# A change to a kernel

A Trainium2 kernel in Tile for eight cores. Each change is traced through the code before it is run; then its result is given, and at the end why.

## The inputs

From the reference program:

~~~python
D_MODEL = 1024
BATCH = 1
SEQ = 256
DEPTH = 2
HEAD_DIM = 64
NORM_EPS = 1e-6
A_HEADS = 8
A_WIDTH = A_HEADS * HEAD_DIM
A_PATTERNS = ((128, 1), (512, 4), (2048, 16))
A_ROT_DIMS = HEAD_DIM // 4
A_ROPE_THETA = 500000.0
B_Q_HEADS = 8
B_KV_HEADS = 2
B_Q_WIDTH = B_Q_HEADS * HEAD_DIM
B_KV_WIDTH = B_KV_HEADS * HEAD_DIM
B_ROPE_THETA = 10000.0
GRID_W = 64
Q_BLOCK = 128
IN_SPLITS = (A_WIDTH, A_WIDTH, A_WIDTH, B_Q_WIDTH, B_KV_WIDTH, B_KV_WIDTH, D_MODEL, D_MODEL)
IN_COLS = sum(IN_SPLITS)
IN_OFFSETS = tuple(int(v) for v in np.cumsum(IN_SPLITS)[:-1])
N_EXPERTS = 32
N_GROUPS = 4
EXPERTS_PER_GROUP = N_EXPERTS // N_GROUPS
TOP_K = 2
D_FF_EXPERT = D_MODEL // 2
MOE_BLOCK = 256
kernel_name = "hybrid_dilated_gqa_grouped_moe_block"
_drawn_inputs = setup_float32
def setup_float32(seed: int = 0) -> dict:
    key = jax.random.key(0)
    ks = jax.random.split(key, 18)
    def nrm(k, shape, scale):
        return jax.random.normal(k, shape, jnp.float32) * scale
    return {
        "x": nrm(ks[0], (BATCH, SEQ, D_MODEL), 1.0),
        "c": nrm(ks[1], (BATCH, D_MODEL), 1.0),
        "w_ada": nrm(ks[2], (DEPTH, D_MODEL, 6 * D_MODEL), 0.5 * D_MODEL ** -0.5),
        "b_ada": nrm(ks[3], (DEPTH, 6 * D_MODEL), 0.02),
        "g_mix": 1.0 + nrm(ks[4], (DEPTH, D_MODEL), 0.02),
        "w_in": nrm(ks[5], (DEPTH, D_MODEL, IN_COLS), D_MODEL ** -0.5),
        "qn_a": 1.0 + nrm(ks[6], (DEPTH, HEAD_DIM), 0.02),
        "kn_a": 1.0 + nrm(ks[7], (DEPTH, HEAD_DIM), 0.02),
        "qn_b": 1.0 + nrm(ks[8], (DEPTH, HEAD_DIM), 0.02),
        "kn_b": 1.0 + nrm(ks[9], (DEPTH, HEAD_DIM), 0.02),
        "w_pa": nrm(ks[10], (DEPTH, A_WIDTH, D_MODEL), A_WIDTH ** -0.5),
        "w_pb": nrm(ks[11], (DEPTH, B_Q_WIDTH, D_MODEL), B_Q_WIDTH ** -0.5),
        "w_out": nrm(ks[12], (DEPTH, D_MODEL, D_MODEL), D_MODEL ** -0.5),
        "g_ffn": 1.0 + nrm(ks[13], (DEPTH, D_MODEL), 0.02),
        "w_router": nrm(ks[14], (D_MODEL, N_EXPERTS), D_MODEL ** -0.5),
        "w_gate": nrm(ks[15], (DEPTH, N_EXPERTS, D_MODEL, D_FF_EXPERT), D_MODEL ** -0.5),
        "w_up": nrm(ks[16], (DEPTH, N_EXPERTS, D_MODEL, D_FF_EXPERT), D_MODEL ** -0.5),
        "w_down": nrm(ks[17], (DEPTH, N_EXPERTS, D_FF_EXPERT, D_MODEL), D_FF_EXPERT ** -0.5),
    }
def setup_float32(seed=0):
    import zlib
    import numpy as np
    out = dict(_drawn_inputs(seed))
    spreads = {}
    factors = {'g_mix': 5.549, 'qn_a': 8.0, 'kn_a': 5.848, 'qn_b': 8.0, 'kn_b': 5.854}
    for name, (base, spread) in spreads.items():
        noise = np.random.default_rng([zlib.crc32(name.encode()), seed]).standard_normal(out[name].shape)
        drawn = base * np.exp(spread * noise) if base else spread * noise
        out[name] = jnp.asarray(drawn.astype(out[name].dtype))
    for name, factor in factors.items():
        out[name] = (out[name] * factor).astype(out[name].dtype)
    return out
def setup_inputs():
    return {k: jnp.asarray(v).astype(jnp.bfloat16) for k, v in setup_float32(0).items()}
~~~

## The kernel

This version passes the check below. Parts that the changes do not touch are left out, as marked.

~~~python
import numpy as np
from concourse import mybir, bass
ACT = mybir.ActivationFunctionType
OP = mybir.AluOpType
AX = mybir.AxisListType
BF = mybir.dt.bfloat16
F32 = mybir.dt.float32
I32 = mybir.dt.int32
G = [list(range(8))]
ALL = ("core_a", "core_b", "hbm")
CAP = 64
LIM = 64
# ... lines 13 to 28 left out
def _consts():
    C = np.ones((128, 256), np.float32)
    S = np.zeros((128, 256), np.float32)
    RT = np.zeros((128, 128), np.float32)
    t = np.arange(256)
    def rot(base, half, theta, pos):
        fr = np.float32(theta) ** (-np.arange(half, dtype=np.float32) / np.float32(half))
        ang = pos.astype(np.float32)[:, None] * fr
        c, s = np.cos(ang), np.sin(ang)
        for i in range(half):
            a, b = base + i, base + half + i
            C[a], C[b] = c[:, i], c[:, i]
            S[a], S[b] = -s[:, i], s[:, i]
            RT[a, b] = RT[b, a] = 1.0
    rot(0, 8, 500000.0, t)
    rot(64, 16, 10000.0, t // 64)
    rot(96, 16, 10000.0, t % 64)
    BO = np.zeros((128, 128), np.float32)
# ... lines 47 to 53 stand in the diff
        mult += ((t[:, None] % d) == (t[None] % d)) & (np.abs(t[:, None] // d - t[None] // d) <= r)
    lm = np.where(mult > 0, np.log(np.maximum(mult, 1)), -1e30).astype(np.float32)
    import ml_dtypes
    b = ml_dtypes.bfloat16
    hi = lm.astype(b)
    lo = np.where(mult > 0, lm - hi.astype(np.float32), 0).astype(b)
    def tokmajor(m):
        return m.reshape(2, 128, 256).transpose(1, 0, 2).reshape(128, 512)
    U = np.triu(np.ones((128, 128)), 1).astype(b)
    iota = np.arange(1, CAP + 1, dtype=np.float32)
    iota = np.tile(np.where(iota <= LIM, iota, -1000.0), (128, 1)).astype(b)
    cb = np.concatenate([np.eye(128).astype(b), tokmajor(hi), tokmajor(lo), U, np.ones((128, 128)).astype(b), iota], 1)
    return cf, cb
def kernel(tc, ins, outs):
    nc = tc.nc
    V, A, T, P, SY = nc.vector, nc.scalar, nc.tensor, nc.gpsimd, nc.sync
    cf_np, cb_np = _consts()
    cf_d = nc.inline_tensor(cf_np, "cst_f")
    cb_d = nc.inline_tensor(cb_np, "cst_b")
    pid = SY.partition_id()
    pidv = V.partition_id()
    pida = A.partition_id()
    with (
        tc.sbuf_pool(name="cst", bufs=1) as cst,
        tc.sbuf_pool(name="wk", bufs=1) as wk,
        tc.sbuf_pool(name="wp", bufs=1) as wp,
        tc.sbuf_pool(name="ew", bufs=12) as ew,
        tc.psum_pool(name="ps", bufs=1) as psp,
# ... lines 82 to 98 stand in the diff
            hist = []
            def wload(out, in_):
                i = SY.dma_start(out=out, in_=in_)
                if len(hist) >= DEPTH:
                    tc.add_manual_dep(i.ins, hist[-DEPTH].ins.name, mybir.DependencyInfo(mybir.DependencyClass.Sync, mybir.DependencyReason.DATA), reason="throttle")
                hist.append(i)
                return i
            wada0 = ew.tile([128, 8, 2, 128], BF, name="wada0", tag="w")
            for j in (1, 0):
                wload(wada0[:, :, j, :], ins["w_ada"][0].rearrange("(p k) n -> p k n", k=8)[:, :, bass.ds(pid * 128 + j * 1024, 128)])
            cin = cst.tile([128, 8], BF, name="cin")
            A.dma_start(out=cin[:], in_=ins["c"][0].rearrange("(p k) -> p k", k=8))
            xin = cst.tile([128, 2, 128], BF, name="xin")
            A.dma_start(out=xin[:], in_=ins["x"][0].rearrange("(t p) d -> p t d", p=128))
            cb = cst.tile([128, cb_np.shape[1]], BF, name="cb")
            A.dma_start(out=cb[:, 0:128], in_=cb_d[:, 0:128])
            vin = cst.tile([20, 128], BF, name="vin")
            P.dma_start(out=vin[12:14, :], in_=ins["g_mix"][:, :])
            P.dma_start(out=vin[14:16, :], in_=ins["g_ffn"][:, :])
            P.dma_start(out=vin[16:18, 0:64], in_=ins["qn_a"][:, :])
            P.dma_start(out=vin[16:18, 64:128], in_=ins["qn_b"][:, :])
            P.dma_start(out=vin[18:20, 0:64], in_=ins["kn_a"][:, :])
            P.dma_start(out=vin[18:20, 64:128], in_=ins["kn_b"][:, :])
            SY.dma_start(out=vin[0:12, :], in_=ins["b_ada"][:, :].rearrange("l (j n) -> (l j) n", n=1024)[:, bass.ds(pid * 128, 128)])
            cf = cst.tile([128, cf_np.shape[1]], F32, name="cf")
            win = {}
            def load_win(l, part):
# ... lines 126 to 128 left out
                src = ins["w_in"][l].rearrange("(r p) n -> p r n", p=128)
# ... lines 130 to 141 left out
            wpp, wo = {}, {}
            def load_wp(l):
                w = wp.tile([128, 8, 128], BF, name="wpp", tag="wpp", bufs=2)
# ... lines 145 to 147 left out
                w2 = wp.tile([128, 8, 128], BF, name="wo", tag="wo", bufs=2)
# ... lines 149 to 151 left out
            def load_exp(l, e):
# ... lines 153 to 156 left out
                for tl, nm in ((g, "w_gate"), (u, "w_up"), (d, "w_down")):
                    src = ins[nm][l, e].rearrange("(r p) n -> p r n", p=128)
# ... lines 159 to 162 left out
            def load_ada(l):
                n = 2 if l == 0 else 3
                lo = 2048 if l == 0 else 0
# ... lines 166 to 188 left out
            identb = cb[:, 0:128]
            LMh = cb[:, 128:640].rearrange("p (t k) -> p t k", t=2)
            LMl = cb[:, 640:1152].rearrange("p (t k) -> p t k", t=2)
            Utri = cb[:, 1152:1280]
            onesb = cb[:, 1280:1408]
            Ct, St = cf[:, 0:256], cf[:, 256:512]
            RT, BO, identf = cf[:, 512:640], cf[:, 640:768], cf[:, 768:896]
            iotaS = cb[:, 1408:1408 + CAP]
            eps = cst.tile([128, 1], F32, name="eps")
            V.memset(eps[:], 1e-6)
            one = cst.tile([128, 1], F32, name="one")
# ... lines 200 to 207 left out
            vec = cst.tile([128, 20], F32, name="vec")
# ... lines 209 to 223 left out
            mod = {0: {}, 1: {}}
# ... lines 225 to 233 left out
            def ada_part(l, bank):
                if l == 0:
                    condr[0] = silu_c(cinr[:], 1, "r")
                nch = 4 if l == 0 else 6
                pp = ps(bank, [128, nch, 8, 2])
                for j in range(nch):
                    for s_ in range(8):
                        col = j * 1024 + s_ * 128
                        T.matmul(pp[:, j, s_, :], wadaB[l][col // 2048][:, col % 2048:col % 2048 + 128], condr[0][:, 0, :], start=True, stop=True)
                q = wk.tile([128, 8, nch], F32, name="adaq%d" % l)
                V.tensor_copy(q[:].rearrange("p s j -> p j s"), pp[:, :, :, 0])
                V.tensor_tensor(q[:].rearrange("p s j -> p j s"), q[:].rearrange("p s j -> p j s"), pp[:, :, :, 1], OP.add)
                rq = wk.tile([128, 8, nch], F32, name="adar%d" % l)
                collective(rq[:], q[:], "R p S f -> S p R f", "rearrange")
                m = cst.tile([128, nch], F32, name="mod%d" % l)
                V.tensor_reduce(m[:], rq[:].rearrange("p r j -> p j r"), AX.X, OP.add)
                o = 2 if l == 0 else 0
                V.tensor_tensor(m[:], m[:], vec[:, 6 * l + o:6 * l + 6], OP.add)
                for j in range(nch):
                    mod[l][o + j] = m[:, j:j + 1]
            gs = {}
            def mkgs(l, which):
                src = vec[:, (12 if which == 1 else 14) + l:(12 if which == 1 else 14) + l + 1]
                sc = mod[l][1 if which == 1 else 4]
                g_ = cst.tile([128, 1], F32, name="gs%d%d" % (l, which))
                V.scalar_tensor_tensor(g_[:], sc, 1.0, src, OP.add, OP.mult)
                gs[l, which] = g_[:]
            mkgs(0, 1)
            diag, wrs, shr, qcol = {}, {}, {}, {}
            wrf = cst.tile([128, 32], F32, name="wrf")
            V.tensor_copy(wrf[:], wrb[:])
            def prep(l):
                mkgs(l, 2)
                r = cst.tile([128, 160], F32, name="diag%d" % l)
                V.tensor_scalar(r[:, 0:128], identf, gs[l, 2], None, OP.mult)
                V.tensor_scalar(r[:, 128:160], wrf[:], gs[l, 2], None, OP.mult)
                diag[l] = r
                pr = ps(3, [128, 32])
                T.matmul(pr[:], mod[l][3].to_broadcast([128, 128]), wrf[:], start=True, stop=True)
                s = cst.tile([128, 32], F32, name="shr%d" % l)
                V.tensor_copy(s[:], pr[:])
                shr[l] = s
            def collective(dst, src, pat, kind="repeat"):
                with tc.collective(replica_groups=G, shared_outs=[dst], sems=1) as cc:
# ... lines 278 to 307 stand in the diff
                                T.matmul(pg[:, i, f * 64:(f + 1) * 64], wgt[:, r, f * 128:(f + 1) * 128], XT[:, r, e * 64:(e + 1) * 64], start=(r == 0), stop=(r == 7))
                    s_ = wk.tile([128, 256], F32, name="s_", tag="s_", bufs=2)
                    act(s_[:], pg[:, 0, :], ACT.Silu)
                    hd = wk.tile([128, 256], BF, name="hd", tag="hd", bufs=4)
                    V.tensor_tensor(hd[:], pg[:, 1, :], s_[:], OP.mult)
                    hid[e] = hd
# ... lines 314 to 328 stand in the diff
                                T.matmul(pY[64 * i:64 * i + 64, :], hid[e][:, f * 64:(f + 1) * 64], ewt[l, e][2][:, f, n * 512:(n + 1) * 512], start=(f == 0), stop=(f == 3))
# ... lines 330 to 336 stand in the diff
                            T.matmul(pc[:, h, :], Y[:, pr_, r * 128:(r + 1) * 128], PwT[:, pr_, :], start=(pr_ == 0), stop=(pr_ == 1))
                        g2 = sh2[:, r, 1:2]
                        if rnd:
                            V.scalar_tensor_tensor(p5[:, r, :], pc[:, h, :], g2, p5[:, r, :], OP.mult, OP.add)
                        elif h == 0:
                            V.tensor_scalar(p5[:, r, :], pc[:, h, :], g2, None, OP.mult)
# ... lines 343 to 357 stand in the diff
                V.tensor_tensor(p1[:, 513:514], mod[l][0], p1[:, 256:257], OP.subtract)
                V.tensor_copy(p1f[:, 257:259], pss[:])
# ... lines 360 to 378 stand in the diff
                    n = 0
                    for r in range(8):
                        for o in (0, 257):
# ... lines 382 to 416 stand in the diff
                    for r in range(8):
                        for o in (0, 257):
                            T.matmul(pvv[:, t, :], r1[:, r, o + t * 128:o + (t + 1) * 128], w[:, r, 256:384], start=(n == 0), stop=(n == 15))
                            n += 1
                psv = ps(7, [128, 1])
                n = 0
                for r in range(8):
# ... lines 424 to 440 stand in the diff
                    V.tensor_scalar(sg[:, i, :], sg[:, i, :], shg[:], -80.0, OP.add, OP.max)
# ... lines 442 to 599 stand in the diff
                    for e in range(4):
                        load_exp(1, e)
                r5 = wk.tile([128, 8, 256], BF, name="r5", tag="rA")
                if l == 0:
                    collective(r5[:], p5[:], "R p S f -> S p R f", "rearrange")
                    pz = ps(2, [128, 256])
                    for r in range(8):
                        T.matmul(pz[:], identb, r5[:, r, :], start=(r == 0), stop=(r == 7))
                    x3 = wk.tile([128, 256], F32, name="x", tag="x", bufs=2)
                    V.tensor_tensor(x3[:], pz[:], x[:], OP.add)
                    x = x3
                else:
                    pO = [ps(3 + t, [128, 128]) for t in range(2)]
                    for t in range(2):
                        T.matmul(pO[t][:], x[:, t * 128:(t + 1) * 128], identf, start=True, stop=False)
                    collective(r5[:], p5[:], "R p S f -> S p R f", "rearrange")
            p6 = wk.tile([128, 2, 128], BF, name="p6")
            for t in range(2):
# ... lines 618 to 624 stand in the diff
                (SY if t == 0 else A).dma_start(out=ov[:, t], in_=r6[:, :, t * 128:(t + 1) * 128])
        main(False)
        flag = cst.tile([128, 1], F32, name="flag")
        V.tensor_reduce(flag[:], cnt[:], AX.X, OP.max)
        flagi = cst.tile([128, 1], I32, name="flagi")
# ... lines 630 to 634 stand in the diff
~~~

## The check

Each version is built for the chip and then run in the instruction-level simulator with its race detector on. The run must end, and the outputs must be finite and agree with the reference within bounds. A version can fail by a data race, a semaphore race, a deadlock, NaN or inf, wrong values, a read of memory that it has not written, or a refusal by the build. The simulator fills memory that was never written with NaN and refuses most reads of bytes that still belong to an earlier tile. Tile gives a tile its slot at its first write; tiles of one tag take their slots in the order in which the code first writes them, while other ready work may be reordered; a deadlock over slots is found when the kernel is built. The race detector takes semaphore waits and drains, with what follows from them, as order. Queue order serves between TensorE's matmuls and transposes, except in the row-tile case below; on another engine it does not order a compute instruction's write after an earlier compute instruction's read, whatever the distance. It also counts as data races, when nothing orders them, two engines on one PSUM bank and 32-partition quadrant, reads included; two matmuls from different row tiles of one tiling mode into one bank and quadrant; and two Pool instructions in which different Q7 cores both read or both write the same 16 partitions, the cores being counted from each operand's start partition. A wait on an engine's compute instruction covers its earlier compute instructions. Most reads of SBUF or PSUM bytes last written under another tensor's name are refused, padding included.

## Change 1, to the kernel above

~~~diff
--- before.py
+++ after.py
@@ -47,7 +47,7 @@
     BO[:64, :64] = 1.0 / 64
     BO[64:, 64:] = 1.0 / 64
     ID = np.eye(128, dtype=np.float32)
-    cf = np.concatenate([C, S, RT, BO, ID], 1).astype(np.float32)
+    cf = np.concatenate([C, RT @ S, RT, BO, ID], 1).astype(np.float32)
     mult = np.zeros((256, 256), np.float32)
     for w, d in ((128, 1), (512, 4), (2048, 16)):
         r = w // (2 * d)
@@ -82,17 +82,20 @@
     ):
         def ps(i, shape, dt=F32):
             return psp.tile(shape, dt, name="b%d" % i, tag="b%d" % i)
-        seq = []
+        seq = {"t": None, "a": []}
+        def nodep(i, j, why):
+            tc.add_manual_dep(i.ins, j.ins.name, mybir.DependencyInfo(mybir.DependencyClass.NoSync, mybir.DependencyReason.DATA), reason=why)
         def act(*a, **k):
             i = A.activation(*a, **k)
-            return order(i)
-        def order(i):
-            if seq:
-                tc.add_manual_dep(i.ins, seq[-1].ins.name, mybir.DependencyInfo(mybir.DependencyClass.NoSync, mybir.DependencyReason.DATA), reason="table")
-            seq.append(i)
+            if seq["t"] is not None:
+                nodep(i, seq["t"], "table")
+            seq["a"].append(i)
             return i
         def table(name):
-            order(A.preload_act_table_set(name))
+            i = A.preload_act_table_set(name)
+            for j in seq["a"]:
+                nodep(i, j, "table")
+            seq["t"], seq["a"] = i, []
         table("natural_log_exp_and_others")
         cnt = cst.tile([128, 2], F32, name="cnt")
         def main(slow):
@@ -278,30 +281,27 @@
                     (recv,) = cc.sems
                     inc = cc.remote_dma_broadcast_einops(dst, src, remote_sem=recv, **{kind: pat})
                     cc.wait_inc(recv, inc, acquire=[dst])
-            def moe_pass(l, rnd, pm, rs2, wo4, r4, p5):
-                Pd = wk.tile([128, 2, 4, CAP], BF, name="Pd")
-                for t in range(2):
-                    for e in range(4):
-                        V.tensor_scalar(Pd[:, t, e, :], iotaS, pm[:, t, e:e + 1], rs2[:, t:t + 1], OP.is_equal, OP.mult)
+            def dispatch(pm, rs2, r4, t, pX):
+                Pd = wk.tile([128, 4, CAP], BF, name="Pd%d" % t)
+                for e in range(4):
+                    V.tensor_scalar(Pd[:, e, :], iotaS, pm[t][:, e:e + 1], rs2[t][:], OP.is_equal, OP.mult)
+                for r in range(8):
+                    T.matmul(pX[r // 2][:, r % 2, :], r4[t][:, r, 0:128], Pd[:].rearrange("p e s -> p (e s)"), start=(t == 0 and r % 2 == 0), stop=(t == 1), skip_group_check=True)
+            def moe_pass(l, rnd, pm, wo4, pX, p5):
                 XT = wk.tile([128, 8, 4 * CAP], BF, name="XT")
-                for q in range(4):
-                    pX = ps(2 + q, [128, 2, 256])
-                    for h in range(2):
-                        r = 2 * q + h
-                        for t in range(2):
-                            T.matmul(pX[:, h, :], r4[:, r, t * 128:(t + 1) * 128], Pd[:, t].rearrange("p e s -> p (e s)"), start=(t == 0), stop=(t == 1))
-                        s2 = sh2[:, r, 0:1]
-                        if h == 0:
-                            V.tensor_scalar(XT[:, r, :], pX[:, h, :], s2, None, OP.add)
-                        else:
-                            A.activation(XT[:, r, :], pX[:, h, :], ACT.Identity, bias=s2)
+                for r in range(8):
+                    s2 = sh2[:, r, 0:1]
+                    if r % 2 == 0:
+                        V.tensor_scalar(XT[:, r, :], pX[r // 2][:, 0, :], s2, None, OP.add)
+                    else:
+                        A.activation(XT[:, r, :], pX[r // 2][:, 1, :], ACT.Identity, bias=s2)
                 Pw = wk.tile([128, 2, 4, CAP], BF, name="Pw")
                 PwT = wk.tile([128, 2, 256], BF, name="PwT")
                 Y = wk.tile([128, 2, 1024], BF, name="Y")
                 hid = {}
                 for e in range(4):
                     g, u, d = ewt[l, e]
-                    pg = ps((6, 7, 0, 1)[e], [128, 2, 256])
+                    pg = ps((4, 5, 6, 7)[e], [128, 2, 256])
                     for i, wgt in enumerate((g, u)):
                         for f in range(4):
                             for r in range(8):
@@ -314,15 +314,15 @@
                     if e == 1:
                         for t in range(2):
                             for e_ in range(4):
-                                V.tensor_scalar(Pw[:, t, e_, :], iotaS, pm[:, t, e_:e_ + 1], wo4[:, t, e_:e_ + 1], OP.is_equal, OP.mult)
-                        pw_ps = ps(2, [128, 2, 256], BF)
+                                V.tensor_scalar(Pw[:, t, e_, :], iotaS, pm[t][:, e_:e_ + 1], wo4[t][:, e_:e_ + 1], OP.is_equal, OP.mult)
+                        pw_ps = ps(3, [128, 2, 256], BF)
                         for pr_ in range(2):
                             for t in range(2):
                                 T.transpose(pw_ps[:, pr_, t * 128:(t + 1) * 128], Pw[:, t, 2 * pr_:2 * pr_ + 2].rearrange("p e s -> p (e s)"), identb)
                         V.tensor_copy(PwT[:], pw_ps[:])
                 for pr_ in range(2):
                     for n in range(2):
-                        pY = ps((3, 4, 5, 2)[2 * pr_ + n], [128, 512])
+                        pY = ps((0, 1, 2, 3)[2 * pr_ + n], [128, 512])
                         for f in range(4):
                             for i in range(2):
                                 e = 2 * pr_ + i
@@ -330,7 +330,7 @@
                         V.tensor_copy(Y[:, pr_, n * 512:n * 512 + 256], pY[:, 0:256])
                         A.copy(Y[:, pr_, n * 512 + 256:n * 512 + 512], pY[:, 256:512])
                 for q in range(4):
-                    pc = ps((6, 7, 0, 1)[q], [128, 2, 256])
+                    pc = ps((4, 5, 6, 7)[q], [128, 2, 256])
                     for h in range(2):
                         r = 2 * q + h
                         for pr_ in range(2):
@@ -343,15 +343,18 @@
                         else:
                             A.activation(p5[:, r, :], pc[:, h, :], ACT.Copy, scale=g2)
             W1 = 518
-            W4 = 452
+            def half(t_):
+                return slice(t_ * 128, (t_ + 1) * 128)
+            def tmp(nm, n=256):
+                return wk.tile([128, n], F32, name=nm, tag="tmp%d" % n, bufs=8 if n == 256 else 6)
             for l in range(2):
                 p1f = wk.tile([128, W1 // 2], F32, name="p1")
                 p1 = p1f[:].bitcast(BF)
-                sq = wk.tile([128, 256], F32, name="sqx", tag="tmp", bufs=12)
+                sq = tmp("sqx")
                 A.activation(sq[:], x[:], ACT.Square)
                 pss = ps(7, [128, 2])
                 for t in range(2):
-                    T.matmul(pss[:, t:t + 1], sq[:, t * 128:(t + 1) * 128], one[:], start=True, stop=True)
+                    T.matmul(pss[:, t:t + 1], sq[:, half(t)], one[:], start=True, stop=True)
                 A.activation(p1[:, 0:256], x[:], ACT.Copy, scale=gs[l, 1])
                 V.scalar_tensor_tensor(p1[:, 257:513], x[:], gs[l, 1], p1[:, 0:256], OP.mult, OP.subtract)
                 V.tensor_copy(p1[:, 256:257], mod[l][0])
@@ -360,19 +363,26 @@
                 r1f = wk.tile([128, 8, W1 // 2], F32, name="r1", tag="rA")
                 collective(r1f[:], p1f[:], "R p f -> S p R f")
                 r1 = r1f[:].bitcast(BF)
+                qc = cst.tile([128, 1], F32, name="qc")
+                V.tensor_scalar(qc[:], vec[:, 16 + l:17 + l], 0.125, None, OP.mult)
+                tabs = []
+                for i, (src, sc_) in enumerate(((Ct, qc[:]), (St, qc[:]), (Ct, vec[:, 18 + l:19 + l]), (St, vec[:, 18 + l:19 + l]))):
+                    tb_ = wk.tile([128, 256], F32, name="tab%d" % i)
+                    A.activation(tb_[:], src, ACT.Copy, scale=sc_)
+                    tabs.append(tb_)
                 if l == 0:
                     ada_part(0, 2)
                     prep(0)
                 ssq = wk.tile([128, 2], F32, name="ssq")
                 V.tensor_reduce(ssq[:], r1f[:, :, 257:259].rearrange("p r t -> p t r"), AX.X, OP.add)
+                lnv = wk.tile([128, 2], F32, name="lnv")
+                act(lnv[:], ssq[:], ACT.Ln, scale=1.0 / 1024, bias=eps[:])
+                srt = wk.tile([128, 2], F32, name="srt")
+                act(srt[:], lnv[:], ACT.Exp, scale=0.5)
                 rst = wk.tile([128, 2], F32, name="rst")
-                act(rst[:], ssq[:], ACT.Ln, scale=1.0 / 1024, bias=eps[:])
-                act(rst[:], rst[:], ACT.Exp, scale=-0.5)
-                prb = ps(5, [128, 256])
-                for t in range(2):
-                    T.matmul(prb[:, t * 128:(t + 1) * 128], rst[:, t:t + 1].to_broadcast([128, 128]), identf, start=True, stop=True)
-                rb = wk.tile([128, 256], F32, name="rb")
-                A.copy(rb[:], prb[:])
+                act(rst[:], lnv[:], ACT.Exp, scale=-0.5)
+                ems = wk.tile([128, 2], F32, name="ems")
+                V.tensor_scalar(ems[:], ssq[:], 1e-6 / 1024, 1e-12, OP.mult, OP.add)
                 w = win[l]
                 def proj(bank, c0_):
                     p = ps(bank, [128, 257])
@@ -382,35 +392,39 @@
                             T.matmul(p[:], w[:, r, c0_:c0_ + 128], r1[:, r, o:o + 257], start=(n == 0), stop=(n == 15))
                             n += 1
                     return p
-                def headnorm(p, ncol, sc, nm):
-                    t1 = wk.tile([128, 256], F32, name="t1" + nm, tag="tmp", bufs=12)
-                    V.tensor_tensor(t1[:], p[:, 0:256], rb[:], OP.mult)
+                pq = proj(0, 0)
+                pbc = ps(5, [128, 2, 256])
+                for i, v_ in enumerate((srt, rst)):
+                    for t in range(2):
+                        T.matmul(pbc[:, i, half(t)], v_[:, t:t + 1].to_broadcast([128, 128]), identf, start=True, stop=True)
+                sB = wk.tile([128, 256], F32, name="sB")
+                A.copy(sB[:], pbc[:, 0, :])
+                pk = proj(1, 128)
+                def headnorm(p, bank, C_, S_, nm):
+                    pn = ps(bank, [128, 512])
+                    for t in range(2):
+                        T.matmul(pn[:, half(t)], ems[:, t:t + 1].to_broadcast([128, 128]), identf, start=(t == 0), stop=False, skip_group_check=True)
                     shc = wk.tile([128, 1], F32, name="shc" + nm)
                     V.tensor_copy(shc[:], p[:, 256:257])
-                    sqz = wk.tile([128, 256], F32, name="sqz" + nm, tag="tmp", bufs=12)
-                    A.activation(sqz[:], t1[:], ACT.Square, bias=shc[:])
-                    zq = wk.tile([128, 256], F32, name="zq" + nm, tag="tmp", bufs=12)
-                    V.tensor_scalar(zq[:], t1[:], shc[:], ncol, OP.add, OP.mult)
-                    pn = ps(6, [128, 512])
-                    T.matmul(pn[:, 0:256], BO, sqz[:], start=True, stop=True)
-                    T.matmul(pn[:, 256:512], RT, zq[:], start=True, stop=True)
-                    rs = wk.tile([128, 256], F32, name="rs" + nm, tag="tmp", bufs=12)
-                    act(rs[:], pn[:, 0:256], ACT.Ln, bias=eps[:])
+                    t1 = tmp("t1" + nm)
+                    V.scalar_tensor_tensor(t1[:], sB[:], shc[:], p[:, 0:256], OP.mult, OP.add)
+                    sqz = tmp("sqz" + nm)
+                    A.activation(sqz[:], t1[:], ACT.Square)
+                    u = tmp("u" + nm)
+                    V.tensor_tensor(u[:], t1[:], S_[:], OP.mult)
+                    ta = tmp("ta" + nm)
+                    P.tensor_tensor(ta[:], t1[:], C_[:], OP.mult)
+                    T.matmul(pn[:, 0:256], BO, sqz[:], start=False, stop=True, skip_group_check=True)
+                    T.matmul(pn[:, 256:512], RT, u[:], start=False, stop=False, skip_group_check=True)
+                    T.matmul(pn[:, 256:512], identf, ta[:], start=False, stop=True, skip_group_check=True)
+                    rs = tmp("rs" + nm)
+                    act(rs[:], pn[:, 0:256], ACT.Ln)
                     act(rs[:], rs[:], ACT.Exp, scale=-0.5)
-                    ta = wk.tile([128, 256], F32, name="ta" + nm, tag="tmp", bufs=12)
-                    V.tensor_tensor(ta[:], zq[:], Ct, OP.mult)
-                    tb = wk.tile([128, 256], F32, name="tb" + nm, tag="tmp", bufs=12)
-                    V.tensor_tensor(tb[:], pn[:, 256:512], St, OP.mult)
-                    V.tensor_tensor(ta[:], ta[:], tb[:], OP.add)
-                    o = wk.tile([128, 256], F32, name="o" + nm, tag="tmp", bufs=12)
-                    V.tensor_tensor(o[:], ta[:], rs[:], OP.mult)
+                    o = tmp("o" + nm)
+                    V.tensor_tensor(o[:], pn[:, 256:512], rs[:], OP.mult)
                     return o
-                qc = wk.tile([128, 1], F32, name="qc")
-                V.tensor_scalar(qc[:], vec[:, 16 + l:17 + l], 0.125, None, OP.mult)
-                pq = proj(0, 0)
-                pk = proj(1, 128)
-                qt = headnorm(pq, qc[:], 1, "q")
-                kt = headnorm(pk, vec[:, 18 + l:19 + l], 1, "k")
+                qt = headnorm(pq, 3, tabs[0], tabs[1], "q")
+                kt = headnorm(pk, 4, tabs[2], tabs[3], "k")
                 pvv = ps(2, [128, 2, 128])
                 for t in range(2):
                     n = 0
@@ -424,17 +438,62 @@
                     for o in (256, 513):
                         T.matmul(psv[:], w[:, r, 256:384], r1[:, r, o:o + 1], start=(n == 0), stop=(n == 15))
                         n += 1
+                SS = [ps(0, [128, 2, 256]), ps(1, [128, 2, 256])]
+                for t in range(2):
+                    T.matmul(SS[0][:, t, :], identb, LMh[:, t, :], start=(t == 0), stop=False, skip_group_check=True)
+                    T.matmul(SS[0][:, t, :], identb, LMl[:, t, :], start=False, stop=False, skip_group_check=True)
+                for t in range(2):
+                    T.matmul(SS[0][:, t, :], qt[0:64, half(t)], kt[0:64, :], start=False, stop=True, skip_group_check=True)
+                    T.matmul(SS[1][:, t, :], qt[64:128, half(t)], kt[64:128, :], start=(t == 0), stop=True, skip_group_check=True)
                 shv = wk.tile([128, 1], F32, name="shv")
-                V.tensor_copy(shv[:], psv[:])
                 vh = wk.tile([128, 2, 128], BF, name="vh")
                 vl = wk.tile([128, 2, 128], BF, name="vl")
                 for t in range(2):
                     A.activation(vh[:, t, :], pvv[:, t, :], ACT.Copy, scale=rst[:, t:t + 1])
                     V.scalar_tensor_tensor(vl[:, t, :], pvv[:, t, :], rst[:, t:t + 1], vh[:, t, :], OP.mult, OP.subtract)
-                pga = proj(3, 384)
-                pgb = proj(4, 512)
+                V.tensor_copy(shv[:], psv[:])
+                r2, r2f = [], []
+                for t in range(2):
+                    nm = wk.tile([128, 2], F32, name="nm%d" % t)
+                    pb = wk.tile([128, 2, 256], BF, name="pb%d" % t)
+                    pT = wk.tile([128, 2, 2, 128], BF, name="pT%d" % t)
+                    pp = ps(3 + t, [128, 2, 2, 128], BF)
+                    for h in range(2):
+                        V.tensor_reduce(nm[:, h:h + 1], SS[h][:, t, :], AX.X, OP.max, negate=True)
+                        act(pb[:, h, :], SS[h][:, t, :], ACT.Exp, bias=nm[:, h:h + 1])
+                        for k in range(2):
+                            T.transpose(pp[:, h, k, :], pb[:, h, half(k)], identb)
+                        (V.tensor_copy if h == 0 else A.copy)(pT[:, h], pp[:, h])
+                    py = ps((2, 7)[t], [128, 2, 128])
+                    for h in range(2):
+                        hs = slice(64 * h, 64 * h + 64)
+                        for k in range(2):
+                            T.matmul(py[hs, 1, :], onesb[:, 0:64], pT[:, h, k, :], start=(k == 0), stop=(k == 1))
+                    for h in range(2):
+                        hs = slice(64 * h, 64 * h + 64)
+                        for k in range(2):
+                            T.matmul(py[hs, 0, :], vh[:, k, hs], pT[:, h, k, :], start=(k == 0), stop=False)
+                            T.matmul(py[hs, 0, :], vl[:, k, hs], pT[:, h, k, :], start=False, stop=(k == 1))
+                    rd = tmp("rd%d" % t, 128)
+                    act(rd[:], py[:, 1, :], ACT.Ln)
+                    act(rd[:], rd[:], ACT.Exp, scale=-1.0)
+                    yt = tmp("yt%d" % t, 128)
+                    V.tensor_tensor(yt[:], py[:, 0, :], rd[:], OP.mult)
+                    p2f = wk.tile([128, 130], F32, name="p2%d" % t)
+                    p2 = p2f[:].bitcast(BF)
+                    V.tensor_copy(p2f[:, 128:129], mod[l][3])
+                    V.tensor_copy(p2f[:, 129:130], mod[l][5])
+                    A.activation(p2[:, 0:128], yt[:], ACT.Identity, bias=shv[:])
+                    V.scalar_tensor_tensor(p2[:, 128:256], yt[:], shv[:], p2[:, 0:128], OP.add, OP.subtract)
+                    rr = wk.tile([128, 8, 130], F32, name="r2%d" % t, tag="rB%d" % t)
+                    collective(rr[:], p2f[:], "R p f -> S p R f")
+                    r2f.append(rr)
+                    r2.append(rr[:].bitcast(BF))
+                rb = wk.tile([128, 256], F32, name="rb")
+                V.tensor_copy(rb[:], pbc[:, 1, :])
                 sg = wk.tile([128, 2, 256], F32, name="sg")
-                for i, p in enumerate((pga, pgb)):
+                for i in range(2):
+                    p = proj(5 + i, 384 + 128 * i)
                     shg = wk.tile([128, 1], F32, name="shg%d" % i)
                     V.tensor_copy(shg[:], p[:, 256:257])
                     V.tensor_tensor(sg[:, i, :], p[:, 0:256], rb[:], OP.mult)
@@ -442,158 +501,121 @@
                 act(sg[:], sg[:], ACT.Exp, scale=-1.0)
                 act(sg[:], sg[:], ACT.Ln, bias=one[:])
                 act(sg[:], sg[:], ACT.Exp, scale=-1.0)
-                SA = ps(0, [128, 2, 256])
-                SB = ps(1, [128, 2, 256])
-                for t in range(2):
-                    T.matmul(SA[:, t, :], identb, LMh[:, t, :], start=True, stop=False)
-                    T.matmul(SA[:, t, :], identb, LMl[:, t, :], start=False, stop=False)
-                    T.matmul(SA[:, t, :], qt[0:64, t * 128:(t + 1) * 128], kt[0:64, :], start=False, stop=True)
-                for t in range(2):
-                    T.matmul(SB[:, t, :], qt[64:128, t * 128:(t + 1) * 128], kt[64:128, :], start=True, stop=True)
-                nm = wk.tile([128, 2, 2], F32, name="nm")
-                pb = wk.tile([128, 2, 2, 256], BF, name="pb")
-                pT = wk.tile([128, 2, 2, 256], BF, name="pT")
-                for h, S_ in enumerate((SA, SB)):
-                    V.tensor_reduce(nm[:, h, :], S_[:], AX.X, OP.max, negate=True)
-                    for t in range(2):
-                        act(pb[:, h, t, :], S_[:, t, :], ACT.Exp, bias=nm[:, h, t:t + 1])
-                for h in range(2):
-                    pp = ps(6 + h, [128, 2, 256], BF)
-                    for t in range(2):
-                        for k in range(2):
-                            T.transpose(pp[:, k, t * 128:(t + 1) * 128], pb[:, h, t, k * 128:(k + 1) * 128], identb)
-                    if h == 0:
-                        V.tensor_copy(pT[:, h], pp[:])
-                    else:
-                        A.copy(pT[:, h], pp[:])
-                py = ps(2, [128, 256])
-                pd = ps(5, [128, 256])
-                for h in range(2):
-                    hs = slice(64 * h, 64 * h + 64)
-                    for k in range(2):
-                        T.matmul(py[hs, :], vh[:, k, hs], pT[:, h, k, :], start=(k == 0), stop=False)
-                        T.matmul(py[hs, :], vl[:, k, hs], pT[:, h, k, :], start=False, stop=(k == 1))
-                    for k in range(2):
-                        T.matmul(pd[hs, :], onesb[:, 0:64], pT[:, h, k, :], start=(k == 0), stop=(k == 1))
-                rd = wk.tile([128, 256], F32, name="rd", tag="tmp", bufs=12)
-                act(rd[:], pd[:], ACT.Ln)
-                act(rd[:], rd[:], ACT.Exp, scale=-1.0)
-                yt = wk.tile([128, 256], F32, name="yt", tag="tmp", bufs=12)
-                V.tensor_tensor(yt[:], py[:], rd[:], OP.mult)
-                p2f = wk.tile([128, 258], F32, name="p2")
-                p2 = p2f[:].bitcast(BF)
-                V.tensor_copy(p2f[:, 256:257], mod[l][3])
-                V.tensor_copy(p2f[:, 257:258], mod[l][5])
-                A.activation(p2[:, 0:256], yt[:], ACT.Identity, bias=shv[:])
-                V.scalar_tensor_tensor(p2[:, 256:512], yt[:], shv[:], p2[:, 0:256], OP.add, OP.subtract)
-                r2f = wk.tile([128, 8, 258], F32, name="r2", tag="rB")
-                collective(r2f[:], p2f[:], "R p f -> S p R f")
-                r2 = r2f[:].bitcast(BF)
                 if l == 0:
-                    ada_part(1, 5)
+                    ada_part(1, 7)
                     mkgs(1, 1)
                     prep(1)
                 sh2 = wk.tile([128, 8, 2], F32, name="sh2")
-                V.tensor_copy(sh2[:], r2f[:, :, 256:258])
-                pA = ps(3, [128, 256])
-                pB = ps(4, [128, 256])
-                n = 0
-                for r in range(8):
-                    for o in (0, 256):
-                        T.matmul(pA[:], wpp[l][0:64, r, :], r2[0:64, r, o:o + 256], start=(n == 0), stop=(n == 15))
-                        T.matmul(pB[:], wpp[l][64:128, r, :], r2[64:128, r, o:o + 256], start=(n == 0), stop=(n == 15))
-                        n += 1
-                m1 = wk.tile([128, 256], F32, name="m1", tag="tmp", bufs=12)
-                V.tensor_tensor(m1[:], pA[:], sg[:, 0, :], OP.mult)
-                m2 = wk.tile([128, 256], F32, name="m2", tag="tmp", bufs=12)
-                V.tensor_tensor(m2[:], pB[:], sg[:, 1, :], OP.mult)
-                V.tensor_tensor(m1[:], m1[:], m2[:], OP.add)
-                p3 = wk.tile([128, 512], BF, name="p3")
-                A.copy(p3[:, 0:256], m1[:])
-                V.tensor_tensor(p3[:, 256:512], m1[:], p3[:, 0:256], OP.subtract)
-                r3 = wk.tile([128, 8, 512], BF, name="r3", tag="rA")
-                collective(r3[:], p3[:], "R p f -> S p R f")
-                po = ps(0, [128, 256])
-                n = 0
-                for r in range(8):
-                    for o in (0, 256):
-                        T.matmul(po[:], wo[l][:, r, :], r3[:, r, o:o + 256], start=(n == 0), stop=(n == 15))
-                        n += 1
+                V.tensor_copy(sh2[:], r2f[0][:, :, 128:130])
+                r3t = wk.tile([128, 2, 8, 256], BF, name="r3", tag="rA")
+                r3 = []
+                for t in range(2):
+                    pAB = [ps((0, 2)[t], [128, 128]), ps((1, 3)[t], [128, 128])]
+                    n = 0
+                    for r in range(8):
+                        for o in (0, 128):
+                            for i in range(2):
+                                T.matmul(pAB[i][:], wpp[l][64 * i:64 * i + 64, r, :], r2[t][64 * i:64 * i + 64, r, o:o + 128], start=(n == 0), stop=(n == 15))
+                            n += 1
+                    m1 = tmp("m1", 128)
+                    V.tensor_tensor(m1[:], pAB[0][:], sg[:, 0, half(t)], OP.mult)
+                    m2 = tmp("m2", 128)
+                    V.tensor_tensor(m2[:], pAB[1][:], sg[:, 1, half(t)], OP.mult)
+                    V.tensor_tensor(m1[:], m1[:], m2[:], OP.add)
+                    p3 = wk.tile([128, 256], BF, name="p3%d" % t)
+                    V.tensor_copy(p3[:, 0:128], m1[:])
+                    V.tensor_tensor(p3[:, 128:256], m1[:], p3[:, 0:128], OP.subtract)
+                    collective(r3t[:, t], p3[:], "R p f -> S p R f")
+                    r3.append(r3t[:, t])
                 x2 = wk.tile([128, 256], F32, name="x", tag="x", bufs=2)
-                V.scalar_tensor_tensor(x2[:], po[:], mod[l][2], x[:], OP.mult, OP.add)
+                r4, r4f = [], []
+                for t in range(2):
+                    po = ps(4 + t, [128, 128])
+                    n = 0
+                    for r in range(8):
+                        for o in (0, 128):
+                            T.matmul(po[:], wo[l][:, r, :], r3[t][:, r, o:o + 128], start=(n == 0), stop=(n == 15))
+                            n += 1
+                    V.scalar_tensor_tensor(x2[:, half(t)], po[:], mod[l][2], x[:, half(t)], OP.mult, OP.add)
+                    sq2 = tmp("sq2", 128)
+                    A.activation(sq2[:], x2[:, half(t)], ACT.Square)
+                    pf = ps(6 + t, [128, 162])
+                    T.matmul(pf[:, 0:160], x2[:, half(t)], diag[l][:], start=True, stop=True)
+                    T.matmul(pf[:, 160:161], sq2[:], one[:], start=True, stop=True)
+                    p4f = wk.tile([128, 130], F32, name="p4%d" % t)
+                    p4 = p4f[:].bitcast(BF)
+                    if t == 0:
+                        V.tensor_copy(p4f[:, 97:129], shr[l][:])
+                    A.copy(p4[:, 0:128], pf[:, 0:128])
+                    V.tensor_copy(p4f[:, 64:97], pf[:, 128:161])
+                    W4 = 130 if t == 0 else 98
+                    rr = wk.tile([128, 8, W4], F32, name="r4%d" % t, tag="rB%d" % t)
+                    collective(rr[:], p4f[:, 0:W4], "R p f -> S p R f")
+                    r4f.append(rr)
+                    r4.append(rr[:].bitcast(BF))
                 x = x2
-                sq2 = wk.tile([128, 256], F32, name="sqx", tag="tmp", bufs=12)
-                A.activation(sq2[:], x[:], ACT.Square)
-                pf = ps(1, [128, 2, 162])
-                for t in range(2):
-                    T.matmul(pf[:, t, 0:160], x[:, t * 128:(t + 1) * 128], diag[l][:], start=True, stop=True)
-                for t in range(2):
-                    T.matmul(pf[:, t, 160:161], sq2[:, t * 128:(t + 1) * 128], one[:], start=True, stop=True)
-                p4f = wk.tile([128, W4 // 2], F32, name="p4")
-                p4 = p4f[:].bitcast(BF)
-                V.tensor_copy(p4f[:, 194:226], shr[l][:])
-                A.copy(p4[:, 0:256].rearrange("p (t d) -> p t d", t=2), pf[:, :, 0:128])
-                V.tensor_copy(p4f[:, 128:194].rearrange("p (t d) -> p t d", t=2), pf[:, :, 128:161])
-                r4f = wk.tile([128, 8, W4 // 2], F32, name="r4", tag="rB")
-                collective(r4f[:], p4f[:], "R p f -> S p R f")
-                r4 = r4f[:].bitcast(BF)
-                lg = wk.tile([128, 98], F32, name="lg")
-                V.tensor_reduce(lg[:], r4f[:, :, 128:226].rearrange("p r t -> p t r"), AX.X, OP.add)
-                lgv = lg[:, 0:66].rearrange("p (t e) -> p t e", t=2)
-                rs2 = wk.tile([128, 2], F32, name="rs2")
-                act(rs2[:], lgv[:, :, 32], ACT.Ln, scale=1.0 / 1024, bias=eps[:])
-                act(rs2[:], rs2[:], ACT.Exp, scale=-0.5)
-                lo_ = wk.tile([128, 2, 32], F32, name="lo_")
-                for t in range(2):
-                    V.scalar_tensor_tensor(lo_[:, t, :], lgv[:, t, 0:32], rs2[:, t:t + 1], lg[:, 66:98], OP.mult, OP.add)
-                mx = wk.tile([128, 2], F32, name="mx")
-                V.tensor_reduce(mx[:], lo_[:], AX.X, OP.max)
-                V.tensor_tensor(lo_[:], lo_[:], mx[:].unsqueeze(2).to_broadcast([128, 2, 32]), OP.subtract)
-                pe = wk.tile([128, 2, 32], F32, name="pe")
-                act(pe[:], lo_[:], ACT.Exp)
+                shl = wk.tile([128, 32], F32, name="shl")
+                V.tensor_reduce(shl[:], r4f[0][:, :, 97:129].rearrange("p r t -> p t r"), AX.X, OP.add)
+                pX = [ps(i, [128, 2, 256]) for i in range(4)]
+                rs2, wo4, pm, selb = [], [], [], []
+                wtmp = []
+                for t in range(2):
+                    lg = wk.tile([128, 33], F32, name="lg%d" % t)
+                    V.tensor_reduce(lg[:], r4f[t][:, :, 64:97].rearrange("p r t -> p t r"), AX.X, OP.add)
+                    rs = wk.tile([128, 1], F32, name="rs2%d" % t)
+                    act(rs[:], lg[:, 32:33], ACT.Ln, scale=1.0 / 1024, bias=eps[:])
+                    act(rs[:], rs[:], ACT.Exp, scale=-0.5)
+                    rs2.append(rs)
+                    lo_ = wk.tile([128, 32], F32, name="lo%d" % t)
+                    V.scalar_tensor_tensor(lo_[:], lg[:, 0:32], rs[:], shl[:], OP.mult, OP.add)
+                    mx = wk.tile([128, 1], F32, name="mx%d" % t)
+                    V.tensor_reduce(mx[:], lo_[:], AX.X, OP.max, negate=True)
+                    pe = wk.tile([128, 32], F32, name="pe%d" % t)
+                    act(pe[:], lo_[:], ACT.Exp, bias=mx[:])
+                    t8 = wk.tile([128, 4, 8], F32, name="t8%d" % t)
+                    pe8 = pe[:].rearrange("p (g e) -> p g e", e=8)
+                    for i in range(4):
+                        V.max(t8[:, i, :], pe8[:, i, :])
+                    sc = wk.tile([128, 4], F32, name="sc%d" % t)
+                    V.tensor_tensor(sc[:], t8[:, :, 0], t8[:, :, 1], OP.add)
+                    smx = wk.tile([128, 1], F32, name="smx%d" % t)
+                    V.tensor_reduce(smx[:], sc[:], AX.X, OP.max)
+                    gsel = wk.tile([128, 4], F32, name="gsel%d" % t)
+                    V.tensor_scalar(gsel[:], sc[:], smx[:], None, OP.is_equal)
+                    sel = wk.tile([128, 4, 8], F32, name="sel%d" % t)
+                    V.tensor_tensor(sel[:], pe8, t8[:, :, 1:2].to_broadcast([128, 4, 8]), OP.is_ge)
+                    sb_ = wk.tile([128, 32], BF, name="selb%d" % t)
+                    V.tensor_tensor(sb_[:].rearrange("p (g e) -> p g e", e=8), sel[:], gsel[:].unsqueeze(2).to_broadcast([128, 4, 8]), OP.mult)
+                    selb.append(sb_)
+                    pp_ = ps(4 + t, [128, 32])
+                    T.matmul(pp_[:], Utri, sb_[:], start=True, stop=(t == 0))
+                    if t:
+                        T.matmul(pp_[:], onesb, selb[0][:], start=False, stop=True)
+                    pm_ = wk.tile([128, 4], F32, name="pm%d" % t)
+                    V.scalar_tensor_tensor(pm_[:], pp_[:, bass.ds(pidv * 4, 4)], 1.0, sb_[:, bass.ds(pidv * 4, 4)], OP.add, OP.mult)
+                    pm.append(pm_)
+                    dispatch(pm, rs2, r4, t, pX)
+                    wtmp.append((pe, smx))
                 table("silu_and_others")
-                t8 = wk.tile([128, 8, 8], F32, name="t8")
-                pe8 = pe[:].rearrange("p t (g e) -> p (t g) e", e=8)
-                for i in range(8):
-                    V.max(t8[:, i, :], pe8[:, i, :])
-                sc = wk.tile([128, 2, 4], F32, name="sc")
-                V.tensor_tensor(sc[:].rearrange("p t g -> p (t g)"), t8[:, :, 0], t8[:, :, 1], OP.add)
-                smx = wk.tile([128, 2], F32, name="smx")
-                V.tensor_reduce(smx[:], sc[:], AX.X, OP.max)
-                rsm = wk.tile([128, 2], F32, name="rsm")
-                V.reciprocal(rsm[:], smx[:])
-                gsel = wk.tile([128, 2, 4], F32, name="gsel")
-                V.tensor_tensor(gsel[:], sc[:], smx[:].unsqueeze(2).to_broadcast([128, 2, 4]), OP.is_equal)
-                sel = wk.tile([128, 8, 8], F32, name="sel")
-                V.tensor_tensor(sel[:], pe8, t8[:, :, 1:2].to_broadcast([128, 8, 8]), OP.is_ge)
-                V.tensor_tensor(sel[:], sel[:], gsel[:].rearrange("p t g -> p (t g)").unsqueeze(2).to_broadcast([128, 8, 8]), OP.mult)
-                selv = sel[:].rearrange("p (t g) e -> p t (g e)", t=2)
-                so = wk.tile([128, 2, 4], F32, name="so")
-                V.tensor_copy(so[:], selv[:, :, bass.ds(pidv * 4, 4)])
-                wo4 = wk.tile([128, 2, 4], F32, name="wo4")
-                V.tensor_copy(wo4[:], pe[:, :, bass.ds(pidv * 4, 4)])
-                for t in range(2):
-                    V.tensor_scalar(wo4[:, t, :], wo4[:, t, :], rsm[:, t:t + 1], None, OP.mult)
-                sob = wk.tile([128, 2, 4], BF, name="sob")
-                V.tensor_copy(sob[:], so[:])
-                pp_ = ps(7, [128, 2, 4])
-                T.matmul(pp_[:, 0, :], Utri, sob[:, 0, :], start=True, stop=True)
-                T.matmul(pp_[:, 1, :], Utri, sob[:, 1, :], start=True, stop=False)
-                T.matmul(pp_[:, 1, :], onesb, sob[:, 0, :], start=False, stop=True)
-                pm = wk.tile([128, 2, 4], F32, name="pm")
-                V.scalar_tensor_tensor(pm[:], pp_[:, 0:2, :], 1.0, so[:], OP.add, OP.mult)
+                for t in range(2):
+                    rsm = wk.tile([128, 1], F32, name="rsm%d" % t)
+                    V.reciprocal(rsm[:], wtmp[t][1][:])
+                    w4 = wk.tile([128, 4], F32, name="wo4%d" % t)
+                    V.tensor_scalar(w4[:], wtmp[t][0][:, bass.ds(pidv * 4, 4)], rsm[:], None, OP.mult)
+                    wo4.append(w4)
                 p5 = wk.tile([128, 8, 256], BF, name="p5")
-                moe_pass(l, 0, pm, rs2, wo4, r4, p5)
+                moe_pass(l, 0, pm, wo4, pX, p5)
                 if slow:
                     for rnd in range(1, ROUNDS):
-                        V.tensor_scalar(pm[:], pm[:], -float(LIM), None, OP.add)
-                        moe_pass(l, rnd, pm, rs2, wo4, r4, p5)
+                        pX = [ps(i, [128, 2, 256]) for i in range(4)]
+                        for t in range(2):
+                            V.tensor_scalar(pm[t][:], pm[t][:], -float(LIM), None, OP.add)
+                            dispatch(pm, rs2, r4, t, pX)
+                        moe_pass(l, rnd, pm, wo4, pX, p5)
                 else:
-                    selb = wk.tile([128, 2, 32], BF, name="selb")
-                    V.tensor_copy(selb[:], selv)
-                    pcn = ps(2, [128, 32])
+                    pcn = ps(4, [128, 32])
                     for t in range(2):
-                        T.matmul(pcn[:], onesb, selb[:, t, :], start=(t == 0), stop=(t == 1))
+                        T.matmul(pcn[:], onesb, selb[t][:], start=(t == 0), stop=(t == 1))
                     V.tensor_reduce(cnt[:, l:l + 1], pcn[:], AX.X, OP.max)
                 table("natural_log_exp_and_others")
                 if l == 0:
@@ -618,7 +640,7 @@
                 for r in range(8):
                     T.matmul(pO[t][:], r5[:, r, t * 128:(t + 1) * 128], identb, start=False, stop=(r == 7))
                 (V.tensor_copy if t == 0 else A.copy)(p6[:, t, :], pO[t][:])
-            r6 = wk.tile([128, 8, 256], BF, name="r6", tag="rB")
+            r6 = wk.tile([128, 8, 256], BF, name="r6", tag="rA")
             collective(r6[:], p6[:].rearrange("p t d -> p (t d)"), "R p f -> S p R f")
             ov = outs[0][0].rearrange("(t p) (r d) -> p t r d", p=128, d=128)
             for t in range(2):
@@ -630,5 +652,5 @@
         V.tensor_copy(flagi[:], flag[:])
         rv = nc.values_load(flagi[0:1, 0:1], min_val=0, max_val=256)
         with tc.If(rv > LIM, name="overflow"):
-            del seq[:]
+            seq["t"], seq["a"] = None, []
             main(True)
~~~

### Trace

1. The hunks in the diff's order.
   - `cf`: the second table becomes `RT @ S`; the shape is unchanged.
   - `seq`: becomes a dict. Each `act` hangs on the last table load, and each table load on all `act`s since the previous one.
   - `dispatch` / `moe_pass`: `Pd0`, `Pd1`; `pX` in banks 0-3, held across both token halves; `pg` and `pc` in 4-7, `pw_ps` in 3, `pY` in 0-3.
   - Scratch: `tmp` splits into `tmp256` (8 buffers) and `tmp128` (6).
   - Norm: `tabs`, `lnv`, `srt`, `ems`; `pbc` in bank 5, `pn` in 3 and 4; one product on Pool.
   - Attention: `SS` in 0 and 1, `pp` in 3+t, `py` in 2 and 7, `p2`/`r2` per half, `r2` in tags `rB0`, `rB1`; gates in 5 and 6; `ada_part(1, 7)`.
   - Per half: `p3`/`r3t` (tag `rA`), `po` 4+t, `pf` 6+t, `p4f` [128,130], and `r4` of width 130 or 98.
   - Router per half; `pp_` in 4+t; `pcn` in 4; `r6` moves to `rA`.

2. Rotary algebra. `RT` swaps a and b, so `(RT @ S)[b] = S[a]`. `u[b] = t1[b]*S[a]*gain[b]`, and the `RT` matmul puts that at a. The old form was `zq[b]*S[a]` with `zq` holding `gain[b]`. The two are equal, and `tabs` carries the gain per partition.

3. Norm algebra. `t1 = sB*shc + p` is the old normalised value times srt. Its mean square needs eps times srt², which is `1e-6*(ssq/1024 + 1e-6)`; `ems` is `ssq*1e-6/1024 + 1e-12`. They match. `P.tensor_tensor` takes only SBUF operands `t1`, `C_`, `ta`, all starting at partition 0, so each Q7 core keeps its own 16 partitions.

4. Do the single `start` flags in `pn` keep the sums? Columns 0:128 start with True, which clears the bank's bits. Columns 128:256 then overwrite on clear bits, `BO` adds over 0:256, `RT` overwrites 256:512 and `identf` adds. The Trainium skill's PSUM page states this: `first_mm` clears bits over the whole bank, and later matmuls overwrite where the bit is clear. `SS[0]` and `SS[1]` follow the same pattern: t=1 lands on clear bits.

5. `pX` at r=0, t=0: start True, columns 0:256 of bank 0. At r=1: start False, columns 256:512 overwritten. At r=7: bank 3, overwritten. At t=1 all eight accumulate. The contraction is over tokens of the half, with `r4[t][:, r, 0:128]` bf16 on the left. Correct, in fast and slow rounds.

6. Bank clashes. `pp` is copied by V for h=0 and then written by transposes for h=1; the tensor's same-bank pairs are serialised across engines by Tile. `py` restarts its bank for slot 0 after slot 1's group is complete; only bits are lost, not data. `pAB` uses rows 0-63 into bank 0 (then 2) and rows 64-127 into bank 1 (then 3), so no two row tiles share a bank. `pbc` keeps bank 5 until `V.tensor_copy(rb[:], pbc[:, 1, :])`, printed ahead of `proj(5 + i, ...)`. No clash.

7. Could slots deadlock? In `tmp256`, a layer writes sqx, then t1, sqz, u, ta, rs, o for q, then for k: 13 tiles over 8 slots. The ninth, k's sqz, needs sqx's slot, which the `pss` matmuls free; the thirteenth, k's o, needs q's ta, which its own matmul frees. Nothing waits on a later tile. `rA` holds r1, r3t, r5; r1's last readers are the gate projections, printed before the r3 collectives. `r6` waits for r5, whose readers precede `p6`. No cycle.

8. Activation tables. All `Exp` and `Ln` of both router halves sit in `seq["a"]` when `table("silu_and_others")` runs, so the load follows them; `Silu` then hangs on that load. On the overflow branch the list is emptied, and the last load before it was `natural_log_exp_and_others`. Closed.

9. Router. `Utri` counts earlier tokens within a half, and `onesb` with `selb[0]` adds the first half's total when t=1. `pm_` takes one PSUM input, `pp_`, and one SBUF input, `sb_`. Values agree with the old form.

10. Are the payloads of the new collectives fully written? `p2f` is 130 wide: bf16 0:256 fill fp32 columns 0-127, and 128 and 129 are copied from `mod`. Full. `p3` is 256 bf16 wide and both halves are written. Full.

11. `p4f = wk.tile([128, 130], F32, ...)`. `A.copy(p4[:, 0:128], ...)` fills fp32 columns 0-63. `V.tensor_copy(p4f[:, 64:97], pf[:, 128:161])` fills 64-96. At t=0, `V.tensor_copy(p4f[:, 97:129], shr[l][:])` fills 97-128. The send is `collective(rr[:], p4f[:, 0:W4], ...)` with W4 = 130, so it reads columns 0-129. Column 129 has no writer.

12. At t=1 the `shr` copy is skipped; columns 0-96 are written and W4 = 98 sends 0-97. Column 97 has no writer. The old payload was 226 wide, with writes 0:128, 128:194 and 194:226, so it was full. No memset of `p4f` stands among its printed lines, and the names `p40` and `p41` have no other printed tile that could have written those bytes under that name.

13. Is the padding harmless because nobody uses it? The receivers read `r4f[0][:, :, 97:129]`, `r4f[t][:, :, 64:97]` and bf16 0:128, so column 129 or 97 never reaches arithmetic, and values would stay right. The check, however, fails a read of unwritten memory, and the broadcast's source access covers 128 × 4 such bytes on every core. This happens in layer 0 at t=0, on every schedule.

14. Remaining places. `cnt`, `pcn` (bank 4 after `pc` of q=0) and `p5` are written before they are read. The growth in `wk` is a few KiB and its total cannot be formed from the printed lines.

15. Weighing: one certain fault, the layer-0 `p4f` send with column 129 unwritten; the t=1 send with column 97 follows. No build refusal, cycle or race was found before it. The forecast is an uninitialised read at that collective. What remains uncertain is whether an unread pad carried by a remote DMA is caught.

Verdict before the run: it reads memory that it has not written, or goes out of bounds (chance of passing: 22 in 100).

### Result

The version read memory that it had not written, or went out of bounds.

~~~text
concourse.bass_interp.WorkerFailure: Worker process crashed during simulation: 1 (exit code 1), 4 (exit code 1), 5 (exit code 1), 6 (exit code 1)
Worker 1 raised RuntimeError: Attempt to read data for sbuf tensor p40_866 (id: 125) accessed memory that's partially uninitialized
(The other workers' errors are in this exception's `raised`, and on stderr.)
~~~

## Trying a fix

Steps 11 and 12 found it: `p40_866` in the message is the t=0 tile `p4f`, sent with column 129 unwritten; at t=1 column 97 follows. A repair must send only written columns, so `W4` becomes 129 and 97, which mends both halves with one line.

~~~diff
--- before.py
+++ after.py
@@ -549,5 +549,5 @@
                     A.copy(p4[:, 0:128], pf[:, 0:128])
                     V.tensor_copy(p4f[:, 64:97], pf[:, 128:161])
-                    W4 = 130 if t == 0 else 98
+                    W4 = 129 if t == 0 else 97
                     rr = wk.tile([128, 8, W4], F32, name="r4%d" % t, tag="rB%d" % t)
                     collective(rr[:], p4f[:, 0:W4], "R p f -> S p R f")
~~~

The sends now end at columns 128 and 96, the last ones written, and the receivers read nothing beyond them. An odd fp32 row width is not new: `r1` has 259 and is bitcast too. The other payloads are full. The risk is a second fault that the crash hid, in the router halves, the `pX` banks held across them or the overflow arm; it seems less likely than a pass. Chance of passing: 74 in 100.

The patched version passed the check.

The pass confirms that the unwritten columns were the fault that stopped the run, and that none behind it fails the check; the patched version was not run on a chip. The patch cures it, since unwritten bytes are no longer sent, and adds no order. It gives up no overlap and no part of the change. Column 129 of `p4f` at t=0, and columns 97 to 129 at t=1, stay allocated, unwritten and unsent. The other place to mend is the writing side: a memset of column 129 at t=0 and of column 97 at t=1 before the send would leave no unwritten column in it, at the price of sending a column that nobody reads.

## Why change 1 failed

The rule that decides is the check's: most reads of memory never written fail, and the read of this broadcast's source is one of them. A `repeat` broadcast like this one reads its whole source on the sending side, so a column that no receiver uses still counts. Before the change `W4 = 452` gave 226 fp32 columns, written as 0:128, 128:194 and 194:226, and that exact fit protected the send.

A chip would likely not be harmed (not run): by the code, receivers read only `97:129`, `64:97` and bf16 `0:128`, so the stray column reaches no arithmetic.

The trace in hindsight. Steps 11 and 12 decided it, and hold when recounted. In step 7, 13 tiles over 8 slots in `tmp256`, the ninth taking sqx's slot, holds too.

The result settles the doubt in step 15: an unread pad carried by the broadcast is caught. The patched version, which differs only in the width sent and in the width of `rr`, bears out steps 2 to 9 as far as the check goes. Step 14 left the space total unformed; the build before the first run had already settled that.

To carry over. When a packed payload is split or resized before a broadcast, add up the columns that the writers fill in every branch, overlaps counted once, and compare the sum with the width sent: here 64 + 33 + 32 = 129 against 130, and 64 + 33 = 97 against 98.
